# A change to a kernel

A Trainium2 kernel in raw Bass. Each change is traced through the code before it is run; then its result is given, and at the end why.

## The inputs

From the reference program:

~~~python
D_MODEL = 1024
BATCH = 1
SEQ = 512
DEPTH = 2
GLA_HEADS = 4
GLA_DK = D_MODEL // 2 // GLA_HEADS
GLA_DV = D_MODEL // GLA_HEADS
GLA_GATE_RANK = 16
GLA_TAU = 16.0
GLA_CHUNK = 64
SWA_HEADS = 16
SWA_KV_HEADS = 2
SWA_HD = 64
WINDOW = 128
SWA_BLOCK = 128
N_BUCKETS = 32
MAX_DISTANCE = 128
PEER_HEADS = 8
PEER_NKEYS = 128
PEER_NEXPERTS = PEER_NKEYS * PEER_NKEYS
PEER_QDIM = 256
PEER_TOPK = 16
PEER_TOKEN_BLOCK = 128
EPS = 1e-6
GLA_QK_W = GLA_HEADS * GLA_DK
GLA_V_W = GLA_HEADS * GLA_DV
SWA_Q_W = SWA_HEADS * SWA_HD
SWA_KV_W = SWA_KV_HEADS * SWA_HD
SPLIT_SIZES = (GLA_QK_W, GLA_QK_W, GLA_V_W, GLA_GATE_RANK, GLA_V_W, SWA_Q_W, SWA_KV_W, SWA_KV_W, D_MODEL, D_MODEL)
IN_W = GLA_QK_W * 2 + GLA_V_W * 2 + GLA_GATE_RANK + SWA_Q_W + SWA_KV_W * 2 + D_MODEL * 2
kernel_name = 'hybrid_gla_swa_peer_block'
_drawn_inputs = setup_inputs
def setup_inputs(seed: int = 0) -> dict:
    key = jax.random.key(seed)
    ks = jax.random.split(key, 21)
    f32 = jnp.float32
    nrm = lambda k, shape, s: jax.random.normal(k, shape, f32) * s
    L, D = DEPTH, D_MODEL
    return {
        'x': nrm(ks[0], (BATCH, SEQ, D), 1.0),
        'c': nrm(ks[1], (BATCH, D), 1.0),
        'w_ada': nrm(ks[2], (L, D, 6 * D), 0.5 * D ** -0.5),
        'b_ada': nrm(ks[3], (L, 6 * D), 0.02),
        'norm1_g': 1.0 + nrm(ks[4], (L, D), 0.02),
        'w_in': nrm(ks[5], (L, D, IN_W), D ** -0.5),
        'gla_gate_w2': nrm(ks[6], (L, GLA_GATE_RANK, GLA_QK_W), GLA_GATE_RANK ** -0.5),
        'gla_gate_b': nrm(ks[7], (L, GLA_QK_W), 0.1),
        'gla_norm_g': 1.0 + nrm(ks[8], (L, GLA_DV), 0.02),
        'swa_qnorm_g': 1.0 + nrm(ks[9], (L, SWA_HD), 0.02),
        'swa_knorm_g': 1.0 + nrm(ks[10], (L, SWA_HD), 0.02),
        'swa_sinks': nrm(ks[11], (L, SWA_HEADS), 0.5),
        'rel_bias': nrm(ks[12], (N_BUCKETS, SWA_HEADS), 0.2),
        'w_up_a': nrm(ks[13], (L, GLA_V_W, D), GLA_V_W ** -0.5),
        'w_up_b': nrm(ks[14], (L, SWA_Q_W, D), SWA_Q_W ** -0.5),
        'w_out': nrm(ks[15], (L, D, D), D ** -0.5),
        'norm2_g': 1.0 + nrm(ks[16], (L, D), 0.02),
        'peer_wq': nrm(ks[17], (L, D, PEER_HEADS * PEER_QDIM), D ** -0.5),
        'peer_subkeys': nrm(ks[18], (L, 2, PEER_NKEYS, PEER_QDIM // 2), (PEER_QDIM // 2) ** -0.5),
        'peer_u': nrm(ks[19], (L, PEER_NEXPERTS, D), D ** -0.5),
        'peer_v': nrm(ks[20], (L, PEER_NEXPERTS, D), 1.0),
    }
def setup_inputs(seed=0):
    import zlib
    import numpy as np
    out = dict(_drawn_inputs(seed))
    spreads = {}
    factors = {'gla_norm_g': 3.495, 'swa_qnorm_g': 7.51, 'swa_knorm_g': 6.515, 'swa_sinks': 53.692}
    for name, (base, spread) in spreads.items():
        noise = np.random.default_rng([zlib.crc32(name.encode()), seed]).standard_normal(out[name].shape)
        drawn = base * np.exp(spread * noise) if base else spread * noise
        out[name] = __import__('jax').numpy.asarray(drawn.astype(out[name].dtype))
    for name, factor in factors.items():
        out[name] = (out[name] * factor).astype(out[name].dtype)
    return out
~~~

## The kernel

This version passes the check below. Parts that the changes do not touch are left out, as marked.

~~~python
from contextlib import ExitStack
import numpy as np
import concourse.bass as bass
from concourse import mybir
ALU = mybir.AluOpType
ACT = mybir.ActivationFunctionType
F32 = mybir.dt.float32
F32R = mybir.dt.float32r
U32 = mybir.dt.uint32
AX_X = mybir.AxisListType.X
P = 128
DEPTH, SEQ, D = 2, 512, 1024
TT = SEQ // P
KC = D // P
# ... lines 15 to 20 left out
PH, NK, TOPK = 8, 128, 16
PICKS = PH * TOPK
DT = TT - 1
DSEQ = DT * P
VB = 6
RING = 8
SPLITS = 4
ROW0 = 9
FIRST_PAIRS = 6
EARLY_BANDS = 10
BAND_BANKS = (0, 1, 4, 5, 6, 7)
ROOTS = (8, 9, 0, 1, 2, 3, 4, 5, 6, 7)
ROOT_BANKS = (4, 5, 6, 7, 2, 3, 6, 7, 2, 3)
LOW0 = 28
# ... lines 35 to 40 stand in the diff
U_VE = U_U + NK
N_SPLIT = U_VE + NK
N_ADA1 = 2 * KC
N_ADA2 = N_ADA - N_ADA1
RAW = 4
FILL = [None if _i % 4 == 0 else U_MIXA + 3 + _i - _i // 4 for _i in range(SH)]
PER_ITEM = 12 * 3 * KC // SH
SWAPPED = {U_OUT - 3: U_OUT - 2, U_OUT - 2: U_OUT - 3}
def held(m):
    return SWAPPED[m] if m in SWAPPED else m
def streamed_at(m):
    return N_ADA2 * (m - 2) // (U_SQ - 2), N_ADA2 * (m - 1) // (U_SQ - 2)
ORDER_OF = []
for _l in range(DEPTH):
# ... lines 55 to 63 left out
    ORDER_OF.append(_o + [("w", m) for m in range(U_WQ + 2, N_SPLIT)])
START = [sum(len(o) for o in ORDER_OF[:_l]) for _l in range(DEPTH + 1)]
PLACE = [{u: START[_l] + p for p, u in enumerate(ORDER_OF[_l])} for _l in range(DEPTH)]
SLOT = [{u: p - NK * _l for u, p in PLACE[_l].items()} for _l in range(DEPTH)]
COPIES_M = 32
def copies_by(l, p):
    first, last = PLACE[l]["w", U_SQ] - START[l], PLACE[l]["w", U_MIXB] - START[l]
    return COPIES_M * min(max(p - first + 1, 0), last - first) // (last - first)
COLUMN_UNITS = ([(m, "act") for m in range(U_Q, U_V)] + [(m, "act") for m in range(U_SQ, U_MIXA)]
                + [(m, "act" if held(m) % 2 == 0 else "dve") for m in range(U_MIXA, U_OUT)]
                + [(m, "dve") for m in range(U_WQ, U_U)] + [(m, "act") for m in range(U_U, U_VE)])
ORDER = {m: n for n, (m, _) in enumerate(COLUMN_UNITS)}
DONE = {}
for _m, _e in COLUMN_UNITS:
    DONE[_m] = (_e, sum(1 for k, e in COLUMN_UNITS if e == _e and k <= _m))
ACT_DONE = sum(1 for _, e in COLUMN_UNITS if e == "act")
DVE_DONE = sum(1 for _, e in COLUMN_UNITS if e == "dve")
C_IDENT, C_IOTA, C_SCAN, C_CAUSAL, C_HEADS, C_ONES, N_CONST = 0, 128, 256, 768, 896, 1024, 1152
# ... lines 82 to 111 left out
def clears_by(l, p):
    first, last = PLACE[l]["w", U_SQ] - START[l], PLACE[l]["w", U_U - 8] - START[l]
    return CLEARS * min(max(p - first + 1, 0), last - first) // (last - first)
# ... lines 115 to 131 left out
def trunk(nc, stream, x_in, c_in, cols_in, rows_in, w2_in, sub_in, rel_in, onehot_in, mask_in, const_in,
          out):
    band_d = nc.dram_tensor("band_bias", (SH, P * 384), F32, kind="Internal").ap()
    act_d = nc.dram_tensor("expert_act", (NK * P * SEQ, 1), F32, kind="Internal").ap()
    act_units = act_d.rearrange("(i j t) o -> i j (t o)", i=NK, j=P)
# ... lines 137 to 141 left out
    def at(name, kb, shape, dt=F32):
        return nc.alloc_sbuf_tensor_at(name, shape, dt, offset=base + int(kb * 1024))
    x = at("x", 0, [P, TT, D])
    raw = at("raw", 16, [P, RAW, 1024])
    w_hi = at("w_hi", 32, [P, 2, 1024], F32R)
    w_lo = at("w_lo", 40, [P, 2, 1024], F32R)
    h_hi = at("h_hi", 48, [P, KC, SEQ], F32R)
    h_lo = at("h_lo", 64, [P, KC, SEQ], F32R)
# ... lines 150 to 156 left out
    Z = 95
# ... lines 158 to 206 left out
    cand = at("cand", Z + 64, [P, TT, 256])
    best = at("best", Z + 68, [P, TT, PH, TOPK])
    posi = at("posi", Z + 70, [P, TT, PH, TOPK], U32)
    half_i = at("half_i", Z + 72, [P, PICKS], U32)
    half_f = at("half_f", Z + 72.5, [P, PICKS])
    picked = at("picked", Z + 73, [P, 2, PICKS])
    gden = at("gden", Z + 74.5, [P, 16])
    match = at("match", Z + 76, [P, PH * TOPK, TOPK])
    pair_s = at("pair_s", Z + 84, [P, TT, 2, P])
    pair_t = at("pair_t", Z + 88, [P, TT, 2, TOPK])
    pair_i = at("pair_i", Z + 88.5, [P, TT, 2, TOPK], U32)
# ... lines 218 to 223 stand in the diff
    acts0 = at("acts0", Z + 25.5, [P, PICKS])
    gate_r = at("gate_r", Z + 26, [P, DT, PH, TOPK])
    gate_v = at("gate_v", Z + 28, [P, DT, PH, TOPK])
    gate_i = at("gate_i", Z + 29.5, [P, DT, PH, TOPK], U32)
    same = at("same", Z + 84, [P, DT * TOPK * (PICKS - TOPK)])
    gate_f = at("gate_f", Z + 106, [P, DT, PH, TOPK])
    zeros = at("zeros", Z + 100, [P, 512])
    g_hi = at("g_hi", Z + 0, [P, 2, 8, DSEQ], F32R)
    raw_more = at("raw_more", 48, [P, RING - RAW, 1024])
    w_hi_more = at("w_hi_more", 64, [P, SPLITS - 2, 1024], F32R)
    w_lo_more = at("w_lo_more", 72, [P, SPLITS - 2, 1024], F32R)
# ... lines 235 to 248 left out
    with ExitStack() as ctx:
        ps = ctx.enter_context(nc.psum_tensor("ps", [P, 8, 512], F32))
        def sem(name):
            return ctx.enter_context(nc.semaphore(name))
        raw_loaded = [sem(f"raw_loaded{b}") for b in range(RAW)]
        ada_used, hi_ready, lo_ready, unit_used = sem("ada_used"), sem("hi_ready"), sem("lo_ready"), sem("unit_used")
        c_loaded, ada_first_loaded = sem("c_loaded"), [sem(f"ada_first_loaded{b}") for b in range(KC)]
        band_loaded, mod_ready = sem("band_loaded"), sem("mod_ready")
        col_act, col_dve, row_done = sem("col_act"), sem("col_dve"), sem("row_done")
# ... lines 258 to 285 left out
        gel_stored = [sem("gel_stored0"), sem("gel_stored1")]
        ag_loaded, w_prod, w_hi_ready, w_ready = ([sem(f"ag_loaded{b}") for b in range(4)], sem("w_prod"),
                                                  sem("w_hi_ready"), sem("w_ready"))
        out_ready, out_stored, down_lo = sem("out_ready"), sem("out_stored"), sem("down_lo")
        tile_done, row_tile = sem("tile_done"), sem("row_tile")
        x_half, half_sq, xn_act = sem("x_half"), sem("half_sq"), sem("xn_act")
        down_stored, row_added = sem("down_stored"), sem("row_added")
        acts_got = [sem(f"acts_got{g}") for g in range(PH)]
        down_loaded = [sem(f"down_loaded{u}") for u in range(RING)]
        down_got = [sem(f"down_got{b}") for b in range(VB)]
        act_step, dve_step, fence = sem("act_step"), sem("dve_step"), sem("fence")
        w2_loaded = sem("w2_loaded")
        block = ctx.enter_context(nc.Block())
        def used(l, m):
# ... lines 300 to 305 stand in the diff
            return w_hi[:, n % SPLITS, :] if n % SPLITS < 2 else w_hi_more[:, n % SPLITS - 2, :]
        def down_low(n):
            return w_lo[:, n % SPLITS, :] if n % SPLITS < 2 else w_lo_more[:, n % SPLITS - 2, :]
        def logits_of(i):
            return logit[:, i % 3] if i % 3 < 2 else logit_2[:]
        def state_at(c, h):
            return state[:, c % 3, h, :] if c % 3 < 2 else state_2[:, h, :]
        def band_at(h):
            return band_a[:, h, :] if h < 10 else band_b[:, h - 10, :] if h < 15 else band_c[:, 0, :]
        def late_bands(c):
            return range(2 * c, 2 * c + 2) if 2 * c >= EARLY_BANDS else ()
# ... lines 317 to 319 left out
        def _(sp):
            def load(place, b):
                sp.dma_start(raw[:, b, :], stream[bass.ds(place, 1)].rearrange("o p f -> p (o f)")
                             ).then_inc(raw_loaded[b], 16)
            def load_split(l, m, b):
                sp.wait_ge(lo_ready, m + (l * U_VE - RAW + 1))
                load(m + (PLACE[l]["w", 0 + U_U] - U_U + N_ADA1), b)
            def load_down(l, n):
                if n < RAW:
                    sp.wait_ge(lo_ready, (l + 1) * U_VE - RAW + n + 1)
                elif n < RING:
                    sp.wait_ge(unit_used, used(l, U_VE - 1))
# ... lines 332 to 344 left out
            def load_listed(l, first, last):
                for p in range(first, last):
                    slot = SLOT[l][ORDER_OF[l][p]]
                    if p < RAW and l:
                        sp.wait_ge(down_lo, l * NK - RING + p + 1)
                    elif p >= RAW:
                        kind, k = ORDER_OF[l][p - RAW]
                        if kind == "w":
                            sp.wait_ge(lo_ready, l * U_VE + held(k) + 1)
                        else:
                            sp.wait_ge(ada_used, ada_count(l, k))
                    load(N_ADA1 + START[l] + p, slot % RAW)
# ... lines 357 to 381 left out
            for l in range(DEPTH):
                load_listed(l, 0 if l else 2, RAW)
                if l == 0:
                    bands = band_d.rearrange("h (p c) -> p h c", p=P)
                    load_listed(0, RAW, RAW + 2)
# ... lines 387 to 395 left out
                load_listed(l, RAW if l else RAW + 2, 2 * RAW)
# ... lines 397 to 400 left out
                load_listed(l, 2 * RAW, swa)
# ... lines 402 to 411 left out
                load_listed(l, swa, swa + RAW)
                at_item = swa + RAW
# ... lines 414 to 420 left out
                queries = PLACE[l]["w", U_WQ + RAW] - START[l]
# ... lines 422 to 424 left out
                load_listed(l, queries, queries + RAW)
                for m in range(U_WQ + 2 * RAW, U_U + 124):
                    load_split(l, m, m % RAW)
                    if 0 <= m - U_U < NK - COPIES_M:
                        copy_down(l, COPIES_M + m - U_U)
                def load_pair(pair, b):
                    src = bass.ds(pair * 2, 2)
                    sp.dma_start(a_in[:, b], act_units[src, :, P:SEQ].rearrange("i j t -> j i t")
# ... lines 433 to 437 left out
                load_split(l, U_U + 124, 0)
                for tt in range(DT):
                    sp.wait_ge(gate_put[tt], (l + 1) * PICKS * 16)
                for s in range(2):
                    sp.wait_ge(gel_stored[s], 16 * (l * (NK // 2) + 12) + 16)
                for b in range(4):
                    load_pair(b, b)
                for n in range(125, NK):
                    load_split(l, U_U + n, n % RAW)
                for n in range(RAW):
# ... lines 448 to 450 left out
                for n in range(RAW, RING):
                    load_down(l, n)
                for s in range(2):
                    sp.wait_ge(gel_stored[s], 16 + (l + 1) * (NK // 2) * 16)
# ... lines 455 to 465 left out
        def _(act):
            step = Chain(act, act_step)
            def copy(o, i):
                return act.activation(o, i, ACT.Copy)
            def split_at(l, m, r, s, b):
                act.wait_ge(raw_loaded[b], (r + 1) * 16)
                act.wait_ge(unit_used, used(l, m) - 2)
                copy(w_hi[:, s, :], raw[:, b, :]).then_inc(hi_ready, 1)
            def split_next(l, m):
                slot = SLOT[l]["w", held(m)]
                split_at(l, m, slot // RAW, m % 2, slot % RAW)
            def split_early(l, m):
                slot = SLOT[l]["w", m]
                act.wait_ge(raw_loaded[slot % RAW], (slot // RAW + 1) * 16)
                copy(w_hi[:, m, :], raw[:, slot % RAW, :]).then_inc(hi_ready, 1)
            def load_sqrt():
                act.activation(spare[:], const[:, C_ONES:C_ONES + 1], ACT.Sqrt)
            def split_down(l, n):
                act.wait_ge(down_loaded[n % RING], 16 * (l * (NK // RING) + n // RING + 1))
                act.wait_ge(unit_used, used(l, U_VE + n - SPLITS if n >= SPLITS else U_VE - 2 + min(n, 1)))
                copy(down_hi(n), down_raw(n)).then_inc(hi_ready, 1)
            def column_out(l, m, dst, func=ACT.Copy):
                act.activation(dst, ps[0:dst.shape[0], ORDER[m] % 2, :], func).then_inc(col_act, 1)
# ... lines 489 to 493 left out
            def rows_out(l, m):
# ... lines 495 to 498 left out
                for tt in range(TT):
                    if tt < TT - 1:
                        act.wait_ge(row_tile, (l * 4 + g) * (TT - 1) + tt + 1)
                    else:
                        act.wait_ge(unit_used, used(l, m))
                    act.activation(dst[:, tt, w], ps[:, 4 + tt, :], ACT.Copy if m < U_R else ACT.Silu).then_inc(row_done, 1)
            def after_unit(l, m):
                if m in (U_V + 3, U_V + 7, U_R + 3, U_R + 7):
                    rows_out(l, m)
                act.wait_ge(unit_used, used(l, m))
# ... lines 509 to 511 left out
                elif m < U_LR:
                    column_out(l, m, k_g[:, m - U_K, :])
                elif m == U_LR:
                    column_out(l, m, lrT[:])
                elif m in range(U_SQ, U_SV):
                    square(l, m)
                    column_out(l, m, qT_s[:, m - U_SQ, :] if m < U_SK else kT_s[:, m - U_SK, :])
                elif m == U_SV:
                    column_out(l, m, vT_s[:])
                elif m in range(U_MIXA, U_MIXB, 2):
# ... lines 522 to 525 left out
                elif held(m) in range(U_MIXB, U_OUT, 2):
# ... lines 527 to 541 left out
            def second_squares(k, first, last):
                for tt in range(first, last):
# ... lines 544 to 546 left out
            def first_norm():
                for h in range(EARLY_BANDS):
                    act.wait_ge(band_mm, h + 1)
                    copy(band_at(h), ps[:, BAND_BANKS[h % len(BAND_BANKS)], 0:384]).then_inc(band_out, 1)
# ... lines 551 to 561 left out
                for c in range(KC):
# ... lines 563 to 570 left out
                    copy(h_hi[:, c, :], hf[:, c % 4, :]).then_inc(hhi_ready, 1)
                    for h in late_bands(c):
                        act.wait_ge(band_mm, h + 1)
                        copy(band_at(h), ps[:, 2 + h % 2, 0:384]).then_inc(band_out, 1)
            def norm(k):
# ... lines 576 to 587 left out
                def upper(c):
# ... lines 589 to 592 left out
                    copy(h_hi[:, c, :], hf[:, c % 4, :]).then_inc(hhi_ready, 1)
# ... lines 594 to 600 left out
            def transposed_hi(dst, count):
                for c in range(KC):
                    act.wait_ge(tr_mm, count // 2 + c + 1)
                    copy(dst[:, c, :], ps[:, 4 + c % 4, :]).then_inc(tr_hi, 1)
            act.sem_inc(gel_stored[0], 16)
            act.sem_inc(gel_stored[1], 16)
# ... lines 607 to 615 left out
            for l in range(DEPTH):
# ... lines 617 to 637 left out
                def keep_tail(h):
                    act.wait_ge(tail_mm, l * GH + h + 1)
                    copy(ktail[:, h], ps[:, 0, :].rearrange("p (a b) -> p a b", a=TT)).then_inc(tail_ready, 1)
                for m in range(U_V, U_SQ):
# ... lines 642 to 645 left out
                    elif n in (1, 3, 5, 7):
# ... lines 647 to 665 left out
                def keep_pT(i):
# ... lines 667 to 669 left out
                    copy(pT[:, i % 2], ps[:, 6:8, :].rearrange("p a (b c) -> p (a b) c", b=4)).then_inc(pT_ready, 1)
# ... lines 671 to 681 left out
                def keep_ob(g):
                    act.wait_ge(os_mm, l * SH + 2 * g + 2)
                    copy(ob_hi[:, g, :], ps[:, 2 + g % 2, :]).then_inc(tr_hi, 1)
# ... lines 685 to 689 left out
                for i in range(SH + 1):
                    if i == 0:
                        after_unit(l, U_MIXA + 3)
                    elif FILL[i - 1]:
# ... lines 694 to 702 left out
                def keep_mixed(first, last):
                    for c in range(first, last):
                        act.wait_ge(mixed_sum, l * KC + c + 1)
                        copy(h_hi[:, c, :], mixedT[:, c, :]).then_inc(mixed_hi, 1)
# ... lines 707 to 723 left out
                copy(sub_hi[:], sub_raw[:]).then_inc(subhi_ready, 1)
                def keep_scores(n):
                    act.wait_ge(score_mm, l * 16 + n + 1)
                    copy(scores[:, :, n, :], ps[:, 2 + n % 2, :].rearrange("p (a b) -> p a b", a=TT)
                         ).then_inc(score_ready, 1)
                for m in range(U_WQ, U_U):
                    n = m - U_WQ
                    act.wait_ge(unit_used, used(l, m))
                    split_next(l, m + 2)
                    if n >= 2:
                        act.wait_ge(score_mm, l * 16 + n - 1)
                    copy(q_hi[:, n % 2, :], ps[:, ORDER[m] % 2, :]).then_inc(qhi_ready, 1)
# ... lines 736 to 756 stand in the diff
                        if e0 + b in EXP_AT:
                            g = EXP_AT.index(e0 + b)
                            act.wait_ge(gexp_in, l * 4 + g + 1)
                            picks = best[:, :, 2 * g:2 * g + 2, :]
                            act.activation(picks, picks, ACT.Exp).then_inc(gexp, 1)
                    return extra
# ... lines 763 to 770 stand in the diff
                experts(0, 4, 124, pair_hi)
                split_down(l, 2)
                split_down(l, 3)
                for n in range(NK - 1):
                    act.wait_ge(unit_used, used(l, U_VE + n))
                    if n + SPLITS < NK:
                        split_down(l, n + SPLITS)
                    elif l < DEPTH - 1 and n < NK - 2:
                        split_early(l + 1, n + SPLITS - NK)
                    if l < DEPTH - 1 and n == NK - 3:
                        load_sqrt()
                    for j in pairs_lowered_at(n + 2):
                        pair_hi(j)
                if l < DEPTH - 1:
                    first_squares(2 * l + 2)
# ... lines 786 to 791 stand in the diff
                pool.tensor_tensor(w_lo[:, s, :], raw[:, b, :], w_hi[:, s, :].bitcast(F32), ALU.subtract
                                   ).then_inc(lo_ready, 1)
            def fetch_act(k):
                pool.indirect_dma_start(out=acts0[:, k:k + 1], out_offset=None, in_=act_d,
                                        in_offset=bass.IndirectOffsetOnAxis(ap=e_act[:, k:k + 1], axis=0)
                                        ).then_inc(acts_got[k // TOPK], 16)
            def put_gate(l, n):
                h, tt, c = n // (DT * TOPK), n // TOPK % DT, n % TOPK
                if tt == 0 and c == 0:
                    pool.wait_ge(picked_ready, l * PH + h + 1)
                if c == 0 and h:
                    pool.wait_ge(gate_put[tt], 16 * (l * PICKS + h * TOPK))
                pool.indirect_dma_start(out=gate_d[l],
                                        out_offset=bass.IndirectOffsetOnAxis(ap=gate_i[:, tt, h, c:c + 1], axis=0),
                                        in_=gate_v[:, tt, h, c:c + 1], in_offset=None
                                        ).then_inc(gate_put[tt], 16)
            def fetch_row(l, k):
                if k >= VB:
                    pool.wait_ge(row_added, l * PICKS + k - VB + 1)
                pool.indirect_dma_start(out=down[k % VB][:], out_offset=None, in_=down_d[l],
                                        in_offset=bass.IndirectOffsetOnAxis(ap=e_row[:, k:k + 1], axis=0)
                                        ).then_inc(down_got[k % VB], 16)
            for l in range(DEPTH):
                for m in range(U_U):
                    if m in (U_WQ, U_WQ + 1) or (l == 0 and m < 2):
                        continue
                    if m == U_WQ + 2 or (l == 0 and m == 2):
                        pool.wait_ge(lo_ready, l * U_VE + m)
# ... lines 820 to 831 stand in the diff
                for s in range(2):
                    pool.wait_ge(gel_stored[s], 16 + (l + 1) * (NK // 2) * 16)
                for k in range(TOPK):
                    fetch_act(k)
                for k in range(PICKS):
                    fetch_row(l, k)
                    if k + TOPK < PICKS:
# ... lines 839 to 853 stand in the diff
                steps = [(kk, tt) for kk in range(2) for tt in range(tiles)]
                if by_tile:
                    steps = [(kk, tt) for tt in range(tiles) for kk in range(2)]
                for kk, tt in steps:
                    if free and kk == 0:
                        pe.wait_ge(free, before + tt + 1)
                    w = slice(kk * 512, kk * 512 + 512)
                    t = slice(tt * P, tt * P + P)
                    first, last = opens and q == 0 and kk == 0, closes and q == 3 and kk == 1
                    o = ps[:, bank0 + tt, :]
                    pe.matmul(o, sta_hi[:, 2 * q + kk, t], hi[:, w], start=first, stop=False)
                    pe.matmul(o, sta_hi[:, 2 * q + kk, t], lo[:, w], start=False, stop=False)
                    mm = pe.matmul(o, sta_lo[:, 2 * q + kk, t], hi[:, w], start=False, stop=last)
                    if by_tile and kk == 1 and tt < tiles - 1:
                        mm.then_inc(by_tile, 1)
                mm.then_inc(unit_used, 1)
            def column(l, m, mov_hi, mov_lo, width=P, arriving=None, before=0):
                pe.wait_ge(lo_ready, l * U_VE + m + 1)
                n = ORDER[m]
                if n >= 2:
                    eng, count = DONE[COLUMN_UNITS[n - 2][0]]
                    if eng == "act":
# ... lines 876 to 882 stand in the diff
                    if m == U_Q:
                        ready = dict(arriving=h_ready, before=2 * l * KC)
                    if m in range(U_MIXA + 1, U_MIXB, 2):
                        mov = (oa_hi, oa_lo)
                        if m == U_MIXA + 1:
                            ready = dict(arriving=tr_done, before=l * 2 * KC)
                    elif held(m) in range(U_MIXB + 1, U_OUT, 2):
                        mov = (ob_hi, ob_lo)
                        if m == U_MIXB + 1:
                            ready = dict(arriving=tr_done, before=l * 2 * KC + KC)
                    column(l, m, *mov, width=16 if m == U_LR else P, **ready)
                else:
                    j, q = (m - U_V) // 4, (m - U_V) % 4
                    pe.wait_ge(lo_ready, l * U_VE + m + 1)
                    row_unit(q, 4, w_hi[:, m % 2, :], w_lo[:, m % 2, :], h_hi, h_lo, by_tile=row_tile if q == 3 else None,
                             free=row_done if q == 0 and j else None, before=l * 16 + 4 * j - 4)
            def norm_chunk(k, c):
                if c >= 4:
                    pe.wait_ge(hf_act if c % 2 else hf_ready, k * 4 + (c - 4) // 2 + 1)
                for tt in range(TT):
                    if c == 0:
                        pe.wait_ge(*((xn_act, k + 1) if tt == 2 else (xn_ready, k * 3 + min(tt, 2) + 1)))
                    mm = pe.transpose(ps[:, 4 + c % 4, tt * P:(tt + 1) * P], xn[:, tt, c * P:(c + 1) * P], ident)
                mm.then_inc(xT_mm, 1)
# ... lines 907 to 909 left out
            def first_units():
# ... lines 911 to 923 left out
                for c in range(KC):
# ... lines 925 to 931 left out
                    if c == 0:
                        pe.wait_ge(lo_ready, 2)
                    w = slice(c * P, c * P + P)
                    for u in range(2):
                        o = ps[:, u, :]
                        pe.matmul(o, w_hi[:, u, w], h_hi[:, c, :], start=c == 0, stop=False)
                        pe.matmul(o, w_lo[:, u, w], h_hi[:, c, :], start=False, stop=False)
                        mm = pe.matmul(o, w_hi[:, u, w], h_lo[:, c, :], start=False, stop=c == KC - 1)
                        if c == KC - 1:
                            mm.then_inc(unit_used, 1)
            def transposed(src, count):
                for c in range(KC):
                    if c >= 4:
                        pe.wait_ge(tr_done, count + c - 3)
                    for tt in range(TT):
                        mm = pe.transpose(ps[:, 4 + c % 4, tt * P:(tt + 1) * P], src[:, tt, c * P:(c + 1) * P], ident)
                    mm.then_inc(tr_mm, 1)
            pe.sem_inc(unit_used, 2)
            pe.wait_ge(consts_loaded, 16 * 2)
            first_units()
            for l in range(DEPTH):
# ... lines 953 to 957 left out
                pe.wait_ge(col_act, l * ACT_DONE + DONE[U_LR][1])
# ... lines 959 to 963 left out
                def tail(h):
# ... lines 965 to 968 left out
                    for p in range(TT):
                        mm = pe.transpose(ps[:, 0, p * P:(p + 1) * P], k_g[:, h, p * P:(p + 1) * P], ident)
                    mm.then_inc(tail_mm, 1)
# ... lines 972 to 979 left out
                def updates(l, p, half):
# ... lines 981 to 983 left out
                    for h in (2 * half, 2 * half + 1):
                        for e in range(2 if p < TT - 1 else 1):
                            r = slice(64 * e, 64 * e + 64)
                            mm = pe.matmul(ps[:, 4 + e, h % 2 * 256:h % 2 * 256 + 256], ktail[r, h, p, :],
                                           v_g[r, p, h * DV:(h + 1) * DV], start=True, stop=True)
                    mm.then_inc(upd_mm, 1)
                for p in range(TT):
# ... lines 991 to 996 left out
                    for h in range(GH):
                        mm = pe.matmul(ps[:, 6, h * P:(h + 1) * P], kinv[:, h, p * P:(p + 1) * P],
                                       q_g[:, h, p * P:(p + 1) * P], start=True, stop=True)
                    mm.then_inc(attn_mm, 1)
# ... lines 1001 to 1017 left out
                    for h in range(GH):
# ... lines 1019 to 1025 left out
                        mm = pe.matmul(o[64:128], q_g[:, h, t0 + 64:t0 + 128], state_at(2 * p + 1, h), start=False, stop=True,
                                       skip_group_check=True)
                    mm.then_inc(o_mm, 1)
# ... lines 1029 to 1031 left out
                for b in range(TT):
                    mm = pe.transpose(ps[:, 3, b * P:(b + 1) * P], vT_s[:, b * P:(b + 1) * P], ident)
                mm.then_inc(vs_mm, 1)
# ... lines 1035 to 1038 left out
                def roots(first, last):
                    for n in range(first, last):
# ... lines 1041 to 1045 left out
                def logits(i):
# ... lines 1047 to 1049 left out
                    for b in (2 * half, 2 * half + 1):
                        for hh in range(2):
                            r, o = slice(HD * hh, HD * hh + HD), ps[:, 4 + hh, b % 2 * 256:b % 2 * 256 + 256]
                            q = qT_s[r, g, b * P:(b + 1) * P]
                            if b == 0:
                                mm = pe.matmul(o[:, 128:256], q, kT_s[r, g // 4, 0:P], start=True, stop=True)
                            else:
                                mm = pe.matmul(o, q, kT_s[r, g // 4, (b - 1) * P:(b + 1) * P], start=True, stop=True)
                    mm.then_inc(logit_mm, 1)
                def probs(i):
# ... lines 1060 to 1063 left out
                    for hh in range(2):
                        for j in range(1 - i % 2, 4):
                            mm = pe.transpose(ps[:, 6 + hh, j * P:j * P + P],
                                              lg[:, 2 * hh + j // 2, j % 2 * P:j % 2 * P + P], ident)
                    mm.then_inc(pT_mm, 1)
                def values(i):
# ... lines 1070 to 1074 left out
                    for b in (2 * half, 2 * half + 1):
                        for side in range(0 if b else 1, 2):
                            for hh in range(2):
                                o = ps[HD * hh:HD * hh + HD, 2 + g % 2, b * P:b * P + P]
                                mm = pe.matmul(o, v_s[:, b - 1 + side, kv], pT[:, i % 2, 4 * hh + b % 2 * 2 + side, :],
                                               start=side == 0 or b == 0, stop=side == 1, skip_group_check=True)
                    mm.then_inc(os_mm, 1)
                def fill(i):
                    for n in range(i * PER_ITEM, (i + 1) * PER_ITEM):
                        m, c, term = U_MIXA + 4 + n // (3 * KC), n // 3 % KC, n % 3
                        mov_hi, mov_lo = (oa_hi, oa_lo) if m % 2 != U_MIXA % 2 else (h_hi, h_lo)
                        bank = ORDER[m] % 2
                        o, w = ps[:, bank, :], slice(c * P, c * P + P)
                        if n % (3 * KC) == 0:
                            pe.wait_ge(lo_ready, l * U_VE + m + 1)
                            eng, count = DONE[COLUMN_UNITS[ORDER[m] - 2][0]]
                            if eng == "act":
                                pe.wait_ge(col_act, l * ACT_DONE + count)
                            else:
                                pe.wait_ge(col_dve, l * DVE_DONE + count)
                        if term == 0:
                            pe.matmul(o, w_hi[:, m % 2, w], mov_hi[:, c, :], start=c == 0, stop=False)
                        elif term == 1:
                            pe.matmul(o, w_lo[:, m % 2, w], mov_hi[:, c, :], start=False, stop=False)
                        else:
                            mm = pe.matmul(o, w_hi[:, m % 2, w], mov_lo[:, c, :], start=False, stop=c == KC - 1)
                            if c == KC - 1:
                                mm.then_inc(unit_used, 1)
# ... lines 1103 to 1122 left out
                for m in range(U_MIXB + 1, U_OUT):
                    unit(l, m)
                    if m == U_MIXB + 1:
                        pe.wait_ge(diag_ready, l + 1)
                        for j in range(16):
                            mm = pe.matmul(ps[:, 4 + j // 4, j % 4 * P:j % 4 * P + P], const[:, C_ONES:C_ONES + P],
                                           diag[:, j, :], start=True, stop=True)
                        mm.then_inc(grow_mm, 1)
                for m in range(U_OUT, U_WQ):
                    q, j = (m - U_OUT) % 4, (m - U_OUT) // 4
                    pe.wait_ge(lo_ready, l * U_VE + m + 1)
                    if j == 0:
                        pe.wait_ge(mixed_ready, l * KC + 2 * q + 2)
                    row_unit(q, 4, w_hi[:, m % 2, :], w_lo[:, m % 2, :], h_hi, h_lo, by_tile=tile_done if q == 3 else None,
                             free=row_dve if q == 0 and j else None, before=l * TT)
                norm(2 * l + 1)
                def score(n):
# ... lines 1140 to 1145 left out
                    for tt in range(TT):
                        t = slice(tt * P, tt * P + P)
                        o = ps[:, 2 + n % 2, t]
                        pe.matmul(o, q_hi[:, n % 2, t], sub_hi[:, k], start=True, stop=False)
                        pe.matmul(o, q_hi[:, n % 2, t], sub_lo[:, k], start=False, stop=False)
                        mm = pe.matmul(o, q_lo[:, n % 2, t], sub_hi[:, k], start=False, stop=True)
                    mm.then_inc(score_mm, 1)
                for n in range(16):
                    column(l, U_WQ + n, h_hi, h_lo, arriving=None if n else h_ready, before=(2 * l + 1) * KC)
                    if n:
                        score(n - 1)
                def experts(i, n, first, extra=None):
                    for b in range(4):
# ... lines 1159 to 1170 stand in the diff
                            pe.wait_ge(w_ready, g * 4 + (l * 64 + u + 1))
                        pe.wait_ge(down_lo, g * 8 + (l * NK + u + 1))
                        row_unit(u % 4, 2 + u // 4 * DT, down_hi(u), down_low(u), g_hi[:, s], g_lo[:, s], DT, opens, closes,
                             tile_done if closes and u == 7 else None)
                sum_group(0, 0, opens=True)
                sum_group(1, 1)
                with pe.Fori(1, 7) as i:
                    sum_group(i * 2, 0)
                    sum_group(i * 2 + 1, 1)
                sum_group(14, 0)
                sum_group(15, 1, closes=True)
        @block.vector
        def _(dve):
# ... lines 1184 to 1232 left out
            def lower(l, m, b):
                dve.wait_ge(hi_ready, l * N_SPLIT + m + 1)
                tt_op(w_lo[:, b, :], raw[:, SLOT[l]["w", held(m)] % RAW, :], w_hi[:, b, :].bitcast(F32), ALU.subtract
                      ).then_inc(lo_ready, 1)
            def query_lower(l, b):
                lower(l, U_WQ + b, b)
            def norm_lo(k, c):
                dve.wait_ge(hhi_ready, k * KC + c + 1)
                tt_op(h_lo[:, c, :], hf[:, c % 4, :], h_hi[:, c, :].bitcast(F32), ALU.subtract).then_inc(h_ready, 1)
            def transposed_lo(dst, hi, count):
                for c in range(KC):
                    dve.wait_ge(tr_hi, count + c + 1)
                    tt_op(dst[:, c, :], ps[:, 4 + c % 4, :], hi[:, c, :].bitcast(F32), ALU.subtract).then_inc(tr_done, 1)
# ... lines 1246 to 1250 left out
            def streamed_modulation(l, n, silu):
                slot = SLOT[l]["a", n]
                dve.wait_ge(raw_loaded[slot % RAW], 16 * (slot // RAW + 1))
                modulation_unit(raw[:, slot % RAW, :], silu, n)
# ... lines 1255 to 1265 left out
            def modulation(l, first, count, ready):
                dve.wait_ge(ada_used, ready)
                w = slice(first, first + count)
                step(tt_op(mod[:, w], mod[:, w], cols[:, l, V_BADA + first:V_BADA + first + count], ALU.add))
                a, v = (8, V_N1) if first == 0 else (32, V_N2)
                step(dve.scalar_tensor_tensor(out=mod[:, a:a + 8], in0=mod[:, a:a + 8], scalar=1.0,
                                              in1=cols[:, l, v:v + 8], op0=ALU.add, op1=ALU.mult))
            def decay_of(l, h):
# ... lines 1274 to 1277 left out
                step(tt_op(tmp[:, 2, :], tmp[:, 1, :], soft_of(h), ALU.subtract))
# ... lines 1279 to 1282 left out
                tt_op(tmp[:, 4, :].rearrange("p (c t) -> p c t", t=CHUNK), last, chunks, ALU.subtract).then_inc(decay, 1)
# ... lines 1284 to 1291 left out
            def gated_a(l, c):
                m = U_MIXA + 2 * c + 1
                dve.wait_ge(unit_used, used(l, m))
                dve.wait_ge(col_act, l * ACT_DONE + DONE[m - 1][1])
                tt_op(mixedT[:, c, :], ps[:, ORDER[m] % 2, :], sig_a[:, c % 2, :], ALU.mult).then_inc(col_dve, 1)
            for l in range(DEPTH):
# ... lines 1298 to 1369 left out
                def rooted(first, last):
                    for n in range(first, last):
# ... lines 1372 to 1378 left out
                def ob_lower(g):
                    dve.wait_ge(tr_hi, l * 2 * KC + KC + g + 1)
                    tt_op(ob_lo[:, g, :], ps[:, 2 + g % 2, :], ob_hi[:, g, :].bitcast(F32), ALU.subtract
# ... lines 1382 to 1433 left out
                def mixed_lower(first, last):
                    for c in range(first, last):
                        dve.wait_ge(mixed_hi, l * KC + c + 1)
                        tt_op(h_lo[:, c, :], mixedT[:, c, :], h_hi[:, c, :].bitcast(F32), ALU.subtract
                              ).then_inc(mixed_ready, 1)
                for c in range(KC):
                    if c == 6:
                        mixed_lower(0, 6)
                    elif c == 7:
                        mixed_lower(6, 7)
                    m = held(U_MIXB + 2 * c + 1)
                    dve.wait_ge(unit_used, used(l, m))
                    dve.wait_ge(col_act, l * ACT_DONE + DONE[held(U_MIXB + 2 * c)][1])
# ... lines 1447 to 1449 left out
                    dve.wait_ge(col_dve, l * DVE_DONE + DONE[m][1])
# ... lines 1451 to 1460 left out
                for m in range(U_OUT, U_WQ):
                    if (m - U_OUT) % 4 == 3:
                        dh = (m - U_OUT) // 4
                        w = slice(dh * 512, dh * 512 + 512)
                        for tt in range(TT):
                            if tt < TT - 1:
                                dve.wait_ge(tile_done, l * (2 * TT - 2 + DT - 1) + dh * (TT - 1) + tt + 1)
                            else:
                                dve.wait_ge(unit_used, used(l, m))
# ... lines 1470 to 1477 left out
                dve.wait_ge(x_ready, (2 * l + 1) * TT)
                norm(2 * l + 1)
                query_lower(l, 1)
                if l < DEPTH - 1:
                    modulation(l + 1, 0, N_ADA1, ada_count(l, N_ADA1 - 1))
                dve.wait_ge(subhi_ready, l + 1)
                tt_op(sub_lo[:], sub_raw[:], sub_hi[:].bitcast(F32), ALU.subtract).then_inc(sub_ready, 1)
                lowered = LOW0
                def lower_next():
                    nonlocal lowered
                    if lowered == LOW0:
# ... lines 1489 to 1496 stand in the diff
                        ins = dve.max(tops(j)[:, 0:8], vals(j))
                    settle(ins)
                    between()
                    for j in range(count):
                        ins = dve.match_replace(rest_v(j), tops(j)[:, 0:8], vals(j), LOWEST)
                    settle(ins)
                    between()
                    for j in range(count):
                        ins = dve.max(tops(j)[:, 8:16], rest_v(j))
                        dve.max_index(idx(j)[:, 0:8], tops(j)[:, 0:8], vals(j))
                    settle(ins)
# ... lines 1508 to 1519 left out
                for m in range(U_WQ, U_U):
                    n = m - U_WQ
                    dve.wait_ge(qhi_ready, l * 16 + n + 1)
                    tt_op(q_lo[:, n % 2, :], ps[:, ORDER[m] % 2, :], q_hi[:, n % 2, :].bitcast(F32), ALU.subtract
# ... lines 1524 to 1540 left out
                def choose(g, between=lambda: None):
# ... lines 1542 to 1544 left out
                    tt_op(best[:, :, hs, :], best[:, :, hs, :], tops.unsqueeze(3).to_broadcast([P, TT, 2, TOPK]), ALU.subtract
# ... lines 1546 to 1612 left out
                while lowered < 124:
# ... lines 1614 to 1618 left out
                def pair_lo(j):
                    g, kk = j // 4, j % 4
                    dve.wait_ge(w_hi_ready, l * 64 + j + 1)
                    tt_op(g_lo[:, g % 2, 2 * kk:2 * kk + 2, :], a_in[:, kk], g_hi[:, g % 2, 2 * kk:2 * kk + 2, :].bitcast(F32),
                          ALU.subtract).then_inc(w_ready, 1)
                def split_down(n):
                    dve.wait_ge(hi_ready, l * N_SPLIT + U_VE + n + 1)
                    tt_op(down_low(n), down_raw(n), down_hi(n).bitcast(F32), ALU.subtract).then_inc(down_lo, 1)
# ... lines 1627 to 1645 left out
                split_down(0)
                pair_lo(2)
                split_down(1)
                pair_lo(3)
                rows_n = 0
                for n in range(NK):
                    if n + 2 < NK:
                        split_down(n + 2)
                    if n == ROW0:
                        dve.wait_ge(col_act, (l + 1) * ACT_DONE)
# ... lines 1656 to 1666 left out
                    if n == NK - 4:
                        dve.wait_ge(unit_used, used(l, U_VE + NK - 5))
# ... lines 1669 to 1676 left out
                for tt in range(1, TT):
                    if tt < TT - 1:
                        dve.wait_ge(tile_done, l * (2 * TT - 2 + DT - 1) + 2 * TT - 2 + tt)
                    else:
                        dve.wait_ge(unit_used, used(l, U_VE + NK - 1))
# ... lines 1682 to 1687 left out
def lay_out(x, c, w_ada, b_ada, norm1_g, w_in, gla_gate_w2, gla_gate_b, gla_norm_g, swa_qnorm_g, swa_knorm_g,
# ... lines 1689 to 1703 left out
    at = np.cumsum([0, 512, 512, 1024, 16, 1024, 1024, 128, 128, 1024, 1024])
    for l in range(DEPTH):
# ... lines 1706 to 1712 left out
        split = np.concatenate(units)
        for (kind, k), place in PLACE[l].items():
            if kind == "a":
                stream[N_ADA1 + place] = ada_units[l if k >= N_ADA1 else l + 1, k]
            elif k < U_U:
                stream[N_ADA1 + place] = split[k]
        o = N_ADA1 + PLACE[l]["w", U_U]
# ... lines 1720 to 1745 left out
~~~

## The check

Each version is built for the chip and then run in the instruction-level simulator with its race detector on. The run must end, and the outputs must be finite and agree with the reference within bounds. A version can fail by a data race, a semaphore race, a deadlock, NaN or inf, wrong values, a read of memory that it has not written, or a refusal by the build. The simulator fills memory that was never written with NaN and refuses most reads of bytes that still belong to an earlier tile. The race detector takes semaphore waits and drains, with what follows from them, as order. Queue order serves between TensorE's matmuls and transposes, except in the row-tile case below; on another engine it does not order a compute instruction's write after an earlier compute instruction's read, whatever the distance. It also counts as data races, when nothing orders them, two engines on one PSUM bank and 32-partition quadrant, reads included; two matmuls from different row tiles of one tiling mode into one bank and quadrant; and two Pool instructions in which different Q7 cores both read or both write the same 16 partitions, the cores being counted from each operand's start partition. A wait on an engine's compute instruction covers its earlier compute instructions. Most reads of SBUF or PSUM bytes last written under another tensor's name are refused, padding included.

## Change 1, to the kernel above

~~~diff
--- before.py
+++ after.py
@@ -35,6 +35,7 @@
 SCATTER0 = 12
 EXP_AT = (7, 18, 31, 47)
 CLEARS = 48
+LAST4 = NK - 4
 N_ADA = 6 * KC
 U_Q, U_K, U_LR, U_V, U_R, U_SQ, U_SK, U_SV, U_MIXA, U_MIXB = 0, 4, 8, 9, 17, 25, 33, 35, 36, 52
 U_OUT, U_WQ, U_U = 68, 76, 92
@@ -218,6 +219,9 @@
     pair_r = at("pair_r", Z + 89, [P, TT, 2, P])
     e_id = at("e_id", Z + 75, [P, TT, 32])
     shift = at("shift", Z + 75.5, [P, DT, 32])
+    w_hi_up = at("w_hi_up", Z + 36, [P, 2, 1024], F32R)
+    w_lo_up2 = at("w_lo_up2", Z + 44, [P, 1024], F32R)
+    w_lo_up3 = at("w_lo_up3", Z + 108, [P, 1024], F32R)
     e_act = at("e_act", Z + 24, [P, PICKS], U32)
     e_row = at("e_row", Z + 24.5, [P, PICKS], U32)
     gate0 = at("gate0", Z + 25, [P, PICKS])
@@ -300,6 +304,12 @@
             return l * N_SPLIT + m + 3
         def ada_count(l, n):
             return N_ADA1 + l * N_ADA + (n - N_ADA1 if n >= N_ADA1 else N_ADA2 + n) + 1
+        def up_slot(u):
+            return u % 4 if u < LAST4 else u % 2
+        def up_hi(u):
+            return w_hi[:, up_slot(u), :] if up_slot(u) < 2 else w_hi_up[:, up_slot(u) - 2, :]
+        def up_lo(u):
+            return (w_lo[:, 0, :], w_lo[:, 1, :], w_lo_up2[:], w_lo_up3[:])[up_slot(u)]
         def down_raw(n):
             return raw[:, n % RING, :] if n % RING < RAW else raw_more[:, n % RING - RAW, :]
         def down_hi(n):
@@ -736,21 +746,29 @@
                     if n:
                         keep_scores(n - 1)
                 keep_scores(15)
+                def split_up(i, n, u):
+                    act.wait_ge(raw_loaded[u % RAW], (i * (n // RAW) + ((SLOT[l]["w", U_U] + u) // RAW + 1)) * 16)
+                    act.wait_ge(unit_used, used(l, i * n + (U_U + u)) - (4 if u < LAST4 else 2))
+                    copy(up_hi(u), raw[:, u % RAW, :]).then_inc(hi_ready, 1)
                 def experts(i, n, first, extra=None):
                     for b in range(4):
-                        mm = i * n + (U_U + first + b)
-                        act.wait_ge(unit_used, used(l, mm))
-                        if first + b + 2 < NK:
-                            split_at(l, mm + 2, i * (n // RAW) + (SLOT[l]["w", U_U] + first + b + 2) // RAW, b % 2,
-                                     (b + 2) % RAW)
-                        else:
-                            split_down(l, first + b + 2 - NK)
-                        act.wait_ge(gel_stored[b % 2], i * (n * 8) + 16 * (l * NK + first + b - b % 2) // 2 + 16)
+                        u = first + b
+                        act.wait_ge(unit_used, used(l, i * n + (U_U + u)))
+                        act.wait_ge(gel_stored[b % 2], i * (n * 8) + 16 * (l * NK + u - b % 2) // 2 + 16)
                         act.activation(gel[:, b % 2, :], ps[:, b % 2, :], ACT.Gelu_apprx_tanh).then_inc(col_act, 1)
+                        if u == 0:
+                            split_up(i, n, 2)
+                            split_up(i, n, 3)
+                        if u < LAST4 - 2:
+                            split_up(i, n, u + 4)
+                        elif LAST4 <= u < NK - 2:
+                            split_up(i, n, u + 2)
+                        elif u >= NK - 2:
+                            split_down(l, u + 2 - NK)
                         if extra:
                             extra(b)
-                        act.wait_ge(col_act, i * n + (l * ACT_DONE + DONE[U_U][1] + first + b))
-                        act.dma_start(act_units[bass.ds(i * n + (first + b), 1)].rearrange("o j t -> j (o t)"),
+                        act.wait_ge(col_act, i * n + (l * ACT_DONE + DONE[U_U][1] + u))
+                        act.dma_start(act_units[bass.ds(i * n + u, 1)].rearrange("o j t -> j (o t)"),
                                       gel[:, b % 2, :]).then_inc(gel_stored[b % 2], 16)
                 def gate_exp(e0):
                     def extra(b):
@@ -763,8 +781,9 @@
                 experts(0, 4, 0)
                 for e0 in range(4, 52, 4):
                     experts(0, 4, e0, gate_exp(e0))
-                with act.Fori(13, 31) as i:
+                with act.Fori(13, 30) as i:
                     experts(i, 4, 0)
+                experts(0, 4, 120)
                 def pair_hi(j):
                     act.wait_ge(w_prod, l * 64 + j + 1)
                     copy(g_hi[:, j // 4 % 2, j % 4 * 2:j % 4 * 2 + 2, :], a_in[:, j % 4]).then_inc(w_hi_ready, 1)
@@ -786,6 +805,9 @@
                     second_squares(2 * l + 2, 0, TT)
         @block.gpsimd
         def _(pool):
+            def split_up(l, i, n, u):
+                pool.wait_ge(hi_ready, i * n + (l * N_SPLIT + U_U + u + 1))
+                pool.tensor_tensor(up_lo(u), raw[:, u % RAW, :], up_hi(u).bitcast(F32), ALU.subtract).then_inc(lo_ready, 1)
             def split(hi, b, s=None):
                 s = b % 2 if s is None else s
                 pool.wait_ge(hi_ready, hi + 1)
@@ -820,12 +842,12 @@
                     split(l * N_SPLIT + m, SLOT[l]["w", held(m)] % RAW, m % 2)
                 with pool.Fori(0, SCATTER0 // RAW) as i:
                     for b in range(RAW):
-                        split(i * RAW + (l * N_SPLIT + U_U + b), b)
+                        split_up(l, i, RAW, b)
                 pool.wait_ge(gate_cleared, (l + 1) * CLEARS * 16)
                 lowered = SCATTER0
                 for n in range(DT * PICKS):
                     if n % 2 == 0 and lowered < LOW0:
-                        split(l * N_SPLIT + U_U + lowered, lowered % RAW)
+                        split_up(l, 0, RAW, lowered)
                         lowered += 1
                     put_gate(l, n)
                 pool.wait_ge(down_stored, (l + 1) * NK * 16)
@@ -839,15 +861,15 @@
                         fetch_act(k + TOPK)
         @block.tensor
         def _(pe):
-            def column_unit(m, bank, s, mov_hi, mov_lo, width=P, arriving=None, before=0):
+            def column_unit(bank, sta_hi, sta_lo, mov_hi, mov_lo, width=P, arriving=None, before=0):
                 o = ps[0:width, bank, :]
                 for c in range(KC):
                     if arriving:
                         pe.wait_ge(arriving, before + c + 1)
                     w = slice(c * P, c * P + width)
-                    pe.matmul(o, w_hi[:, s, w], mov_hi[:, c, :], start=c == 0, stop=False)
-                    pe.matmul(o, w_lo[:, s, w], mov_hi[:, c, :], start=False, stop=False)
-                    mm = pe.matmul(o, w_hi[:, s, w], mov_lo[:, c, :], start=False, stop=c == KC - 1)
+                    pe.matmul(o, sta_hi[:, w], mov_hi[:, c, :], start=c == 0, stop=False)
+                    pe.matmul(o, sta_lo[:, w], mov_hi[:, c, :], start=False, stop=False)
+                    mm = pe.matmul(o, sta_hi[:, w], mov_lo[:, c, :], start=False, stop=c == KC - 1)
                 mm.then_inc(unit_used, 1)
             def row_unit(q, bank0, hi, lo, sta_hi, sta_lo, tiles=TT, opens=True, closes=True, by_tile=None, free=None,
                          before=0):
@@ -876,7 +898,7 @@
                         pe.wait_ge(col_act, l * ACT_DONE + count)
                     else:
                         pe.wait_ge(col_dve, l * DVE_DONE + count)
-                column_unit(m, n % 2, m % 2, mov_hi, mov_lo, width, arriving, before)
+                column_unit(n % 2, w_hi[:, m % 2, :], w_lo[:, m % 2, :], mov_hi, mov_lo, width, arriving, before)
             def unit(l, m):
                 if m in ORDER:
                     mov, ready = (h_hi, h_lo), {}
@@ -1159,12 +1181,13 @@
                         e = i * n + (first + b)
                         pe.wait_ge(lo_ready, e + (l * U_VE + U_U + 1))
                         pe.wait_ge(col_act, e + (l * ACT_DONE + DONE[U_U][1] - 2))
-                        column_unit(None, b % 2, b % 2, h_hi, h_lo)
+                        column_unit(b % 2, up_hi(first + b), up_lo(first + b), h_hi, h_lo)
                         if extra:
                             extra(b)
                 experts(0, 4, 0, lambda b: score(15) if b == 0 else None)
-                with pe.Fori(1, NK // 4) as i:
+                with pe.Fori(1, LAST4 // 4) as i:
                     experts(i, 4, 0)
+                experts(0, 4, LAST4)
                 def sum_group(g, s, opens=False, closes=False):
                     for u in range(8):
                         if u < 4:
@@ -1489,8 +1512,8 @@
                         dve.wait_ge(lo_ready, l * U_VE + U_U + LOW0)
                     if lowered < NK:
                         dve.wait_ge(hi_ready, l * N_SPLIT + U_U + lowered + 1)
-                        tt_op(w_lo[:, lowered % 2, :], raw[:, lowered % RAW, :], w_hi[:, lowered % 2, :].bitcast(F32),
-                              ALU.subtract).then_inc(lo_ready, 1)
+                        tt_op(up_lo(lowered), raw[:, lowered % RAW, :], up_hi(lowered).bitcast(F32), ALU.subtract
+                              ).then_inc(lo_ready, 1)
                         lowered += 1
                 def top16(vals, rest_v, tops, idx, count, between=lambda: None):
                     for j in range(count):
~~~

### Trace

1. The diff, hunk by hunk.
- `LAST4 = NK - 4` = 124.
- New SBUF: `w_hi_up` at Z+36 (8 KiB), `w_lo_up2` at Z+44 (4 KiB), `w_lo_up3` at Z+108 (4 KiB).
- New `up_slot`, `up_hi`, `up_lo`: four slots for expert units 0..123, two for 124..127.
- ACT: new `split_up`. `experts` now waits for the unit, runs the Gelu, then splits. Touches `hi_ready`, `unit_used`, `raw_loaded`, `col_act`, `gel_stored`.
- ACT `Fori(13, 31)` becomes `Fori(13, 30)` plus `experts(0, 4, 120)`.
- Pool: new `split_up` on `hi_ready`/`lo_ready`, used for units 0..27.
- PE: `column_unit` takes stationary operands directly; `Fori(1, 31)` plus `experts(0, 4, LAST4)`.
- DVE: `lower_next` uses `up_lo`/`up_hi`.

2. Counts. `used(l, m)` is l·N_SPLIT + m + 3, and `pe.sem_inc(unit_used, 2)` precedes unit 0, so `used(l, m)` means unit m is finished. U_U = 92 is even, so the WQ loop's `split_next(l, m + 2)` leaves units 0 and 1 in `w_hi` slots 0 and 1, matching `up_slot`. Seed agrees.

3. First ACT trip, `experts(0, 4, 0)`. At u = 0 it waits for unit 0, runs its Gelu, then `split_up` for 2, 3 and 4. Unit 2 needs used(94)−4 = used(90), met. Unit 4 needs used(96)−4 = used(92), which is unit 0, the last reader of slot 0. At u = 1 comes unit 5, at 2 unit 6, at 3 unit 7. The `hi_ready` increments come in the order 2,3,4,5,6,7, so the count l·N_SPLIT + U_U + u + 1 means unit u is split. `w_hi_up` is written by ACT before Pool reads it. Good here.

4. Could PE and ACT block each other at the start? PE unit 2 waits for `lo_ready` of 2 and the Gelu of 0. ACT splits 2 after Gelu 0 without needing unit 1. PE unit 1 needs only the earlier split. No cycle.

5. Raw buffers. The load of unit 4 waits `lo_ready` for unit 0, the split of 4 waits `raw_loaded[0]`. In the rolled form each trip adds one load per buffer: `i * (n // RAW)` = i. Consistent.

6. The unrolled calls for 4..51 have u = 4..51. `if u == 0` is false at build time. Unit u splits u+4 only: by the end of call 48..51, unit 55 is split and `hi_ready` stands at the count for u = 55.

7. The rolled call: `with act.Fori(13, 30) as i: experts(i, 4, 0)`. Here `first` is 0, so `u = first + b` is 0, 1, 2, 3 in every trip; the real unit is 4i + u. Is the start-up block `if u == 0: split_up(i, n, 2); split_up(i, n, 3)` excluded from the loop? It tests the Python value u, not i·n + u, and u is 0 at b = 0. The block is therefore traced into the loop body and executes on each of its 17 trips.

8. Trip i = 13, b = 0, real unit 52. ACT waits for unit 52, runs its Gelu, then `split_up(13, 4, 2)`: unit 54, already split at unit 50. Its `raw_loaded[2]` wait was met by the load of unit 54. Its `unit_used` threshold is used(U_U+54)−4, unit 50, also met. It copies `raw[:, 2, :]` into `w_hi_up[:, 0, :]` a second time and increments `hi_ready`. The same happens for unit 55 in slot 3. Then `split_up(13, 4, 4)` gives unit 56 correctly.

9. Is the second write ordered against the readers of slot 2? PE unit 54 waits for `lo_ready` of 54, obtainable from the first split, and for `col_act` through the Gelu of 52. That Gelu precedes the repeated copy, so its completion says nothing of it. PE reads `up_hi(2)` in unit 54, while ACT's last wait covers PE only through unit 52. Neither side is ordered after the other. DVE's lowering of 54 reads the same bytes; its `hi_ready` threshold was met before trip 13, and ACT waits for no lowering later than those unit 52 needed. This is unordered too.

10. Does the raw buffer have the same gap? `load_split` of unit 58 writes `raw[:, 2, :]` once `lo_ready` covers unit 54. The repeated ACT copy may still be reading it. Nothing connects them, so it is another race, and a late copy could even put unit 58's weights into unit 54's slot.

11. `hi_ready` drifts: +2 after trip 13, +34 after trip 29. DVE's wait for unit 57 or 58 can be met by surplus increments before that split exists, so it can read `up_hi` and `raw` ahead of their writers. All the increments come from ACT in its queue order, so this is an overcount exposing data races rather than competing incrementers. Surplus only lets waits pass; it stops nobody.

12. The tail, taken alone: u = 120 splits 124 into slot 0, waiting for unit 122. PE 122 needs Gelu 120, already issued before that split, and `lo_ready` of 122, split at 118. PE 123 needs Gelu 121, and the split of 125 follows it. Units 122 and 123 split nothing, 124 and 125 split 126 and 127, 126 and 127 start `split_down` 0 and 1. No deadlock and no skipped unit.

13. PE trips: i = 1..30 covers 4..123, then 124..127 with slots 0,1,0,1. The slot of a rolled unit is b, equal to (4i+b)%4. Pool's rolled `split_up(l, i, RAW, b)` covers 0..11 with no conditional of the u == 0 kind. These close.

14. Placement: `match` ends at Z+84, `pair_r` at Z+93, `same` at Z+105, `gate_f` at Z+107.5, all clear of Z+108. `g_hi` ends at Z+24 and `gate_i` at Z+31. The positions of `a_in`, `g_lo`, `scores` and others are in lines left out, so overlap with Z+36..48 is not decided. The operands are ordinary SBUF tiles, legal on ACT, Pool, DVE and PE.

15. Weighing: the start-up block repeated inside `act.Fori(13, 30)` is certain from the printed code. The Trainium skill's architecture overview says engines run in parallel and synchronize only through semaphores, and no semaphore separates ACT's second write of slots 2 and 3 from the PE and DVE reads, or its read of `raw` from the next load. Wrong values might follow from the drifting count, but the unordered accesses come first, at trip 13. Forecast: the detector reports a data race around the expert splits.

Verdict before the run: it fails with a data race (chance of passing: 3 in 100).

### Result

The version failed with a data race.

~~~text
RaceCondition: Single-core race (core 0)
READ(raw_50) without proper synchronization with prior op WRITE(raw_50) that updates raw_loaded2 to 800, but this READ only waited on raw_loaded2 >= 784. The prior op is SDMA packets on HWDGE queue of SP (qSPDynamicHW) engines 0,1,2,3,4,5,6,7,8,9,10,11,12,13,14,15 (#374 on engine 0).
Prior Instruction I-751 :  SP DMACopy wait:S[lo_ready]>=147 out=[dt.float32@raw_50_set+2048:[[4096, 128], [1, 1024]]] in=[dt.float32@in_stream_dram_set+28049408:[[1024, 128], [1, 1024]]] queue=qSPDynamicHW mode=Copy oob_is_err=True cce_op=AluOpType.bypass single_packet=False ant_dge_precooked=True  update:S[raw_loaded2]+=16
Current Instruction I-3986 : ACT Activation wait:S[unit_used]>=R[Activation_tmp_3983] out=[dt.float32r@w_hi_up_130_set:[[2048, 128], [1, 1024]]] in=[dt.float32@raw_50_set+2048:[[4096, 128], [1, 1024]], 0, 1, 0] func=ActivationFunctionType.Copy  update:S[hi_ready]++1
~~~

## Trying a fix

Step 10 named this race, on the repeated block of steps 7 and 8: the WRITE is unit 58's load (`lo_ready` >= 147, `raw_loaded2` to 800), the READ is trip 13's second copy of unit 54, waiting for 784. The block must run only in the opening call.

~~~diff
--- before.py
+++ after.py
@@ -751,5 +751,5 @@
                     act.wait_ge(unit_used, used(l, i * n + (U_U + u)) - (4 if u < LAST4 else 2))
                     copy(up_hi(u), raw[:, u % RAW, :]).then_inc(hi_ready, 1)
-                def experts(i, n, first, extra=None):
+                def experts(i, n, first, extra=None, opens=False):
                     for b in range(4):
                         u = first + b
@@ -757,5 +757,5 @@
                         act.wait_ge(gel_stored[b % 2], i * (n * 8) + 16 * (l * NK + u - b % 2) // 2 + 16)
                         act.activation(gel[:, b % 2, :], ps[:, b % 2, :], ACT.Gelu_apprx_tanh).then_inc(col_act, 1)
-                        if u == 0:
+                        if opens and u == 0:
                             split_up(i, n, 2)
                             split_up(i, n, 3)
@@ -779,5 +779,5 @@
                             act.activation(picks, picks, ACT.Exp).then_inc(gexp, 1)
                     return extra
-                experts(0, 4, 0)
+                experts(0, 4, 0, opens=True)
                 for e0 in range(4, 52, 4):
                     experts(0, 4, e0, gate_exp(e0))
~~~

Only the unrolled call for units 0 to 3 now splits 2 and 3, so each trip adds four to `hi_ready` for units 4i+4 to 4i+7, and 120 to 127 follow in order. Every copy then precedes its lowering and the reload of its raw buffer. No memory or wait is added. The remaining risk is a fault hidden until now: an overlap of Z+36 to Z+48 with left-out tensors late in a layer. A pass is the likelier result. Chance of passing: 86 in 100.

The patched version passed the check.

The run confirms that tracing the start-up copies only in the opening call removes the reported race, and that no second fault showed behind it; the patched version was not run on a chip. The patch cures the fault and adds no order. It gives up none of the four-slot change, and the printed code shows no other place with the same slip. The placement at Z+36 to Z+48 passed in the simulator, though its neighbours are in left-out lines.

## Why change 1 failed

The deciding rule is the check's: semaphore waits and drains make order, and no wait covers a reload of `raw` against a second copy of the same unit. Before the change the rolled body split each unit once. The load waited for the unit's lowering, and the lowering for that one copy.

A chip is exposed too: the Trainium skill's architecture overview says that engines synchronize only through semaphores, so a late copy could place unit 58's weights in unit 54's slot (not run).

The trace in hindsight. The forecast was right. Step 7 decided it, by testing the Python `u` in the rolled body, and step 10 named the reported pair. Step 11's count, two surplus `hi_ready` increments per trip and 34 after 17 trips, recounts correctly; the patched version no longer has this drift, nor the rewrite of slots 2 and 3 in step 9. Neither was reported, so what either would have done remains not run. Step 14 left the placement at Z+36 to Z+48 open because of left-out lines; the patched version keeps those tensors and passed, which settles it for the simulator.

To carry over. When a Python condition on a local index guards start-up work in a helper that is also traced inside a `Fori`, check whether the guard holds in the rolled body, and count the extra copies and semaphore increments per trip.
